# A change to a kernel

A Trainium2 kernel in Tile for eight cores. Each change is traced through the code before it is run; then its result is given, and at the end why.

## The inputs

From the reference program:

~~~python
D_MODEL = 1024
BATCH = 1
SEQ = 1024
DEPTH = 1
HEAD_DIM = 64
N_Q_HEADS = D_MODEL // HEAD_DIM
N_KV_HEADS = 2
GQA_GROUP = N_Q_HEADS // N_KV_HEADS
WINDOW = 128
ATTN_WIDTH = N_Q_HEADS * HEAD_DIM
KV_WIDTH = N_KV_HEADS * HEAD_DIM
N_BUCKETS = 32
MAX_DISTANCE = 128
SGU_WIDTH = D_MODEL
SGU_GROUPS = 8
SGU_GROUP_DIM = SGU_WIDTH // SGU_GROUPS
CHUNK = 128
N_BRANCHES = 2
EPS = 1e-6
NEG_INF = -1e30
SPLITS = (ATTN_WIDTH, KV_WIDTH, KV_WIDTH, ATTN_WIDTH, SGU_WIDTH, SGU_WIDTH, SGU_WIDTH, D_MODEL, D_MODEL)
IN_COLS = 2 * ATTN_WIDTH + 2 * KV_WIDTH + 3 * SGU_WIDTH + N_BRANCHES * D_MODEL
kernel_name = "hybrid_swa_sink_gmlp_gated_block"
_drawn_inputs = setup_float32
def setup_float32(seed: int = 0) -> dict:
    key = jax.random.key(0)
    ks = jax.random.split(key, 16)
    f32 = jnp.float32
    nrm = lambda k, shape, s: jax.random.normal(k, shape, f32) * s
    return {
        "x": nrm(ks[0], (BATCH, SEQ, D_MODEL), 1.0),
        "rel_bias": nrm(ks[1], (N_BUCKETS, N_Q_HEADS), 0.5),
        "pre_norm": 1.0 + nrm(ks[2], (DEPTH, D_MODEL), 0.05),
        "post_norm": 1.0 + nrm(ks[3], (DEPTH, D_MODEL), 0.05),
        "w_in": nrm(ks[4], (DEPTH, D_MODEL, IN_COLS), D_MODEL ** -0.5),
        "sinks": nrm(ks[5], (DEPTH, N_Q_HEADS), 0.5),
        "sgu_ln_g": 1.0 + nrm(ks[6], (DEPTH, SGU_WIDTH), 0.05),
        "sgu_ln_b": nrm(ks[7], (DEPTH, SGU_WIDTH), 0.02),
        "w_spatial": nrm(ks[8], (DEPTH, SGU_GROUPS, CHUNK, CHUNK), CHUNK ** -0.5),
        "b_spatial": 1.0 + nrm(ks[9], (DEPTH, SGU_GROUPS, CHUNK), 0.1),
        "w_branch_a": nrm(ks[10], (DEPTH, ATTN_WIDTH, D_MODEL), ATTN_WIDTH ** -0.5),
        "w_branch_b": nrm(ks[11], (DEPTH, SGU_WIDTH, D_MODEL), SGU_WIDTH ** -0.5),
        "w_out": nrm(ks[12], (DEPTH, D_MODEL, D_MODEL), D_MODEL ** -0.5),
    }
def setup_float32(seed=0):
    import zlib
    import numpy as np
    out = dict(_drawn_inputs(seed))
    spreads = {}
    factors = {'sinks': 8.0, 'sgu_ln_g': 2.929, 'sgu_ln_b': 7.314}
    for name, (base, spread) in spreads.items():
        noise = np.random.default_rng([zlib.crc32(name.encode()), seed]).standard_normal(out[name].shape)
        drawn = base * np.exp(spread * noise) if base else spread * noise
        out[name] = __import__('jax').numpy.asarray(drawn.astype(out[name].dtype))
    for name, factor in factors.items():
        out[name] = (out[name] * factor).astype(out[name].dtype)
    return out
def setup_inputs():
    return {k: jnp.asarray(v).astype(jnp.bfloat16) for k, v in setup_float32(0).items()}
~~~

## The kernel

This version passes the check below.

~~~python
import numpy as np
import ml_dtypes
import concourse.bass as bass
from concourse import mybir
from concourse.libnrt import (
    PhysicalAddress,
    get_dma_mask_from_physical,
    logical_to_physical_core_id,
)
BF = mybir.dt.bfloat16
F32 = mybir.dt.float32
ACT = mybir.ActivationFunctionType
ALU = mybir.AluOpType
EPS = 1e-6
NEG = -1e30
WINDOW = 128
N_BUCKETS = 32
MAX_DISTANCE = 128
ROWS = ("core_a", "core_b")
OFF_Q, OFF_K, OFF_V, OFF_GA, OFF_U, OFF_VB, OFF_GB, OFF_MA, OFF_MB = (
    0, 1024, 1152, 1280, 2304, 3328, 4352, 5376, 6400)
def input_shard_spec():
    return {
        "x": (None, ROWS, None),
        "rel_bias": (None, "hbm"),
        "sinks": (None, "hbm"),
        "sgu_ln_g": (None, "hbm"),
        "sgu_ln_b": (None, "hbm"),
        "w_spatial": (None, "hbm", None, None),
        "b_spatial": (None, "hbm", None),
        "w_branch_a": (None, None, "hbm"),
        "w_branch_b": (None, None, "hbm"),
    }
def _peer(arm, rank):
    base = arm.logical - arm.logical % 8
    phys = logical_to_physical_core_id(base + rank, arm.node_id_4)
    pa = PhysicalAddress.from_phys(phys, arm.node_id_4)
    return pa, get_dma_mask_from_physical(arm.pa.phys, phys)
def _mask_between(arm, src, dst):
    base = arm.logical - arm.logical % 8
    s = logical_to_physical_core_id(base + src, arm.node_id_4)
    d = logical_to_physical_core_id(base + dst, arm.node_id_4)
    return get_dma_mask_from_physical(s, d)
def _bucket(dist):
    max_exact = N_BUCKETS // 2
    large = max_exact + (np.log(np.maximum(dist, max_exact) / max_exact)
                         / np.log(MAX_DISTANCE / max_exact)
                         * (N_BUCKETS - max_exact)).astype(np.int32)
    large = np.minimum(large, N_BUCKETS - 1)
    return np.where(dist < max_exact, dist, large).astype(np.int32)
def _constants():
    bf = ml_dtypes.bfloat16
    t = np.arange(384)
    dist = 255 - t
    ok = (dist >= 0) & (dist < WINDOW)
    buck = _bucket(np.clip(dist, 0, None))
    onehot = np.zeros((33, 384), np.float32)
    onehot[buck[ok], t[ok]] = 1.0
    onehot[32, ~ok] = 1.0
    flags = np.zeros((8, 128), np.float32)
    flags[0:2] = NEG
    return onehot.astype(bf), flags
def kernel(tc, ins, outs):
    nc = tc.nc
    POOL, SP = mybir.EngineType.Pool, mybir.EngineType.SP
    PE, V, S, G = nc.tensor, nc.vector, nc.scalar, nc.gpsimd
    x, w_in, out = ins["x"], ins["w_in"], outs[0]
    onehot_np, flags_np = _constants()
    onehot_d = nc.inline_tensor(onehot_np, name="c_onehot")
    flags_d = nc.inline_tensor(flags_np, name="c_flags")
    scr = nc.dram_tensor("bias_scr", [8, 384], BF)
    pace_d = nc.dram_tensor("pace_scr", [16, 8], BF)
    pace_f = nc.dram_tensor("pace_scr_f", [16, 8], F32)
    tags = {"w_vb": "wA", "w_o": "wA", "w_q": "wB", "w_ba": "wB", "w_u": "wC", "w_mb": "wC"}
    with (
        tc.sbuf_pool(name="sb", bufs=1) as sb,
        tc.sbuf_pool(name="wk", bufs=2) as wk,
        tc.psum_pool(name="ps", bufs=8) as pp,
        tc.manual_schedule(),
    ):
        x_sb = sb.tile([128, 2, 1024], BF, name="x_sb")
        ident = sb.tile([128, 128], BF, name="ident")
        gTr = sb.tile([8, 128], BF, name="gTr")
        rel = sb.tile([128, 8], BF, name="rel")
        onehot = sb.tile([128, 384], BF, name="onehot")
        warm = sb.tile([128, 256], BF, name="warm")
        V.memset(warm[:], 0.0)
        V.memset(rel[:], 0.0)
        V.memset(rel[32:33, :], NEG)
        V.memset(onehot[:], 0.0)
        nc.sync.dma_start(out=x_sb[:, 0, 0:512], in_=x[0, 0:128, 0:512])
        nc.scalar.dma_start(out=x_sb[:, 0, 512:1024], in_=x[0, 0:128, 512:1024])
        nc.gpsimd.dma_start(out=gTr[:], in_=ins["pre_norm"][0, :].rearrange("(k p) -> k p", p=128))
        for h in range(2):
            nc.scalar.dma_start(out=x_sb[:, 1, 512 * h:512 * h + 512], in_=x[0, 128:256, 512 * h:512 * h + 512])
        flip = sb.tile([128, 128], BF, name="flip")
        causal = sb.tile([128, 128], BF, name="causal")
        ones = sb.tile([128, 128], BF, name="ones")
        G.memset(ones[:], 1.0)
        G.affine_select(out=ident[:], in_=ones[:], pattern=[[1, 128]], base=0, channel_multiplier=-1,
                        compare_op=ALU.is_equal, fill=0.0)
        nc.gpsimd.dma_start(out=rel[0:32, :], in_=ins["rel_bias"][:, :])
        nc.gpsimd.dma_start(out=onehot[0:33, :], in_=onehot_d[:, :])
        G.affine_select(out=flip[:], in_=ones[:], pattern=[[1, 128]], base=-127, channel_multiplier=1,
                        compare_op=ALU.is_equal, fill=0.0)
        G.affine_select(out=causal[:], in_=ones[:], pattern=[[1, 128]], base=0, channel_multiplier=-1,
                        compare_op=ALU.is_ge, fill=0.0)
        pid = nc.sync.partition_id()
        half = nc.sync.snap(pid % 2)
        c512 = nc.sync.snap(half * 512)
        r512 = nc.sync.snap(512 - half * 512)
        w_src = w_in[0].rearrange("(k p) c -> p k c", p=128)
        def w_tile(name, width=512):
            return sb.tile([128, 8, width], BF, name=name, tag=tags.get(name, name))
        def load_k(t, off, chunks):
            n = 8 // chunks
            for i in range(chunks):
                nc.sync.dma_start(out=t[:, i * n:(i + 1) * n, :],
                                  in_=w_src[:, i * n:(i + 1) * n, bass.ds(half * 512 + off, 512)])
        def load_c(t, off, width=512, chunks=2, parts=None):
            n = width // chunks
            for i in parts or range(chunks):
                nc.sync.dma_start(out=t[:, :, i * n:(i + 1) * n],
                                  in_=w_src[:, :, bass.ds(half * width + off + i * n, n)])
        def load_rows(t, src):
            for j, off in ((0, c512), (1, r512)):
                nc.sync.dma_start(out=t[:, 4 * j:4 * j + 4, :],
                                  in_=src[0, bass.ds(off, 512), :].rearrange("(k p) c -> p k c", p=128))
        def load(name, shape, src, dtype=BF):
            t = sb.tile(shape, dtype, name=name)
            nc.sync.dma_start(out=t[:], in_=src)
            return t
        w_vb = w_tile("w_vb")
        for k, n in ((0, 1), (1, 1), (2, 2), (4, 2), (6, 2)):
            nc.sync.dma_start(out=w_vb[:, k:k + n, :], in_=w_src[:, k:k + n, bass.ds(half * 512 + OFF_VB, 512)])
        paces = []
        def pace(src):
            i = len(paces)
            paces.append(src)
            nc.sync.dma_start(out=(pace_f if src.dtype == F32 else pace_d)[i:i + 1, 0:src.shape[-1]], in_=src)
        w_ga, w_ma, w_bb = (w_tile(n) for n in ("w_ga", "w_ma", "w_bb"))
        brev = sb.tile([128, 8, 256], BF, name="brev")
        postg = sb.tile([128, 512], BF, name="postg")
        xr = sb.tile([128, 512], BF, name="xr")
        pgq = sb.tile([128, 256], BF, name="pgq")
        epst = sb.tile([128, 1], F32, name="epst")
        G.memset(epst[:], EPS)
        xr2 = sb.tile([128, 2, 256], BF, name="xr2")
        st_own = sb.tile([128, 2, 6], F32, name="st_own")
        st_rem = sb.tile([128, 2, 6], F32, name="st_rem")
        kv_own = sb.tile([128, 2, 192], BF, name="kv_own")
        kv_halo = sb.tile([128, 192], BF, name="kv_halo")
        V.memset(kv_halo[:], 0.0)
        gb_own = sb.tile([128, 4, 256], BF, name="gb_own")
        gb_rem = sb.tile([128, 4, 256], BF, name="gb_rem")
        ga_own = sb.tile([128, 4, 256], BF, name="ga_own")
        ga_rem = sb.tile([128, 4, 256], BF, name="ga_rem")
        blocks = ((0, 128), (128, 64), (192, 64))
        m_own = [sb.tile([128, 4, n] if i == 0 else [128, 2, 4, 32], BF, name=f"m_own{i}") for i, (_, n) in enumerate(blocks)]
        m_rem = [sb.tile([128, 4, n if i == 0 else 32], BF, name=f"m_rem{i}") for i, (_, n) in enumerate(blocks)]
        m_sel = [None] + [sb.tile([128, 4, 32], BF, name=f"m_sel{i}") for i in (1, 2)]
        ss_own = [sb.tile([128, 1], BF if i else F32, name=f"ss_own{i}") for i in range(3)]
        ss_rem = sb.tile([128, 1], F32, name="ss_rem")
        fin = [None] + [sb.tile([128, 256], BF, name=f"fin{i}") for i in (1, 2)]
        allr = [[sb.tile([128, 2, 1024], BF, name=f"allr0{h}") for h in range(2)]]
        for i in (1, 2):
            both = sb.tile([128, 2, 1024], BF, name=f"allr{i}")
            allr.append([both[64 * h:64 * h + 64] for h in range(2)])
        shared = [st_rem, kv_halo, gb_rem, ga_rem, *m_rem, ss_rem, *allr[0], *allr[1], *allr[2]]
        neghalf = sb.tile([128, 2], F32, name="neghalf")
        G.memset(neghalf[:], -0.5)
        scrap = sb.tile([128, 1], F32, name="scrap")
        def rsqrt_pool(dst, src, scale):
            G.tensor_scalar(dst, src, scale, EPS, ALU.mult, ALU.add)
            G.tensor_tensor(dst, dst, neghalf[:, 0:dst.shape[1]], ALU.pow)
        with tc.collective(replica_groups=[list(range(8))], shared_outs=[t[:] for t in shared], sems=10) as cc:
            s_kv, s_p, s_q, s_r, s_o = *cc.sems[0:4], cc.sems[4:10]
            s_st, s_gb, s_ga, s_s = s_p, s_q, s_r, s_q
            s_m = (s_p, s_p, s_r)
            def to_partner(dst, src, sem, first=None):
                for arm in tc.SwitchCoreId([POOL]):
                    if first:
                        first(arm)
                    pa, mask = _peer(arm, (arm.logical % 8) ^ 1)
                    cc.remote_dma(dst, src(1 - arm.logical % 2) if callable(src) else src, remote_sem=sem,
                                  pid=pa.pnc, routing_id=pa.rid, dma_engine_mask=mask)
                cc.wait_inc(sem, 16, acquire=[dst])
            S.activation(scrap[:], warm[:, 0:1], ACT.Gelu)
            wps = pp.tile([128, 512], F32, name="wps", tag="ps")
            for i in range(9):
                PE.matmul(wps[:, 0:256], lhsT=warm[:, 0:128], rhs=warm[:], start=True, stop=True)
            xT = sb.tile([128, 8, 256], BF, name="xT")
            ssq = sb.tile([128, 2], F32, name="ssq")
            rs = sb.tile([128, 2], F32, name="rs")
            diag = sb.tile([128, 2, 128], BF, name="diag")
            gT = sb.tile([128, 8], BF, name="gT")
            ext = sb.tile([8, 384], BF, name="ext")
            def bias_rows():
                eps_ = pp.tile([8, 384], F32, name="eps_", tag="ps")
                PE.matmul(eps_[:], lhsT=rel[:], rhs=onehot[:], start=True, stop=True)
                S.copy(ext[:], eps_[:])
            xps = {}
            for b in range(2):
                sq = wk.tile([128, 1024], BF, name="sq")
                S.activation(sq[:], x_sb[:, b, :], ACT.Square, accum_out=ssq[:, b:b + 1])
                for k4 in range(2):
                    ps = xps[k4, b] = pp.tile([128, 4, 128], BF, name="xps", tag="ps")
                    for k in range(4):
                        kk = 4 * k4 + k
                        PE.transpose(ps[:, k, :], x_sb[:, b, kk * 128:(kk + 1) * 128], ident[:])
                        if b == 0 and kk == 3:
                            gps = pp.tile([128, 8], BF, name="gps", tag="ps")
                            PE.transpose(gps[:], gTr[:], ident[0:8, 0:8])
                            V.tensor_copy(gT[:], gps[:])
            for b in range(2):
                for k4 in range(2):
                    V.tensor_tensor(xT[:, 4 * k4:4 * k4 + 4, b * 128:(b + 1) * 128], xps[k4, b][:],
                                    gT[:, 4 * k4:4 * k4 + 4].unsqueeze(2).to_broadcast([128, 4, 128]), ALU.mult)
            w_u = w_tile("w_u")
            w_kv = w_tile("w_kv", 128)
            w_q = w_tile("w_q")
            w_gb = w_tile("w_gb")
            for k in (0, 4):
                nc.sync.dma_start(out=w_u[:, k:k + 4, 0:256],
                                  in_=w_src[:, k:k + 4, bass.ds(half * 512 + OFF_U, 256)])
            for j, off in ((0, OFF_K), (1, OFF_V)):
                nc.sync.dma_start(out=w_kv[:, :, 64 * j:64 * j + 64], in_=w_src[:, :, bass.ds(half * 64 + off, 64)])
            rsqrt_pool(rs[:], ssq[:], 1.0 / 1024)
            for b in range(2):
                V.tensor_scalar(diag[:, b, :], ident[:], rs[:, b:b + 1], None, ALU.mult)
            rB = sb.tile([128, 256], BF, name="rB")
            hT = sb.tile([128, 8, 256], BF, name="hT")
            vps = [pp.tile([128, 512], F32, name="vps", tag="ps") for _ in range(2)]
            for k in range(0, 8, 2):
                for b in range(2):
                    for kk in (k, k + 1):
                        PE.matmul(vps[b][:], lhsT=xT[:, kk, b * 128:(b + 1) * 128], rhs=w_vb[:, kk, :],
                                  start=kk == 0, stop=kk == 7)
                    if k == 2 and b == 1:
                        bias_rows()
                    if k == 4 and b == 0:
                        rps = pp.tile([128, 256], F32, name="rps", tag="ps")
                        PE.matmul(rps[:], lhsT=ones[:], rhs=diag[:].rearrange("p b f -> p (b f)"),
                                  start=True, stop=True)
                        S.copy(rB[:], rps[:])
                        for k2 in range(0, 8, 2):
                            V.tensor_tensor(hT[:, k2:k2 + 2, :], xT[:, k2:k2 + 2, :],
                                            rB[:].unsqueeze(1).to_broadcast([128, 2, 256]), ALU.mult)
            nc.sync.dma_start(out=scr[:, :], in_=ext[:])
            load_c(w_q, OFF_Q, parts=(0,))
            for k in (0, 4):
                nc.sync.dma_start(out=w_u[:, k:k + 4, 256:512],
                                  in_=w_src[:, k:k + 4, bass.ds(half * 512 + OFF_U + 256, 256)])
            nc.sync.dma_start(out=brev[:], in_=bass.AP(scr, 0, [[1, 128], [384, 8], [1, 256]]))
            sinks = load("sinks", [128, 8], ins["sinks"][0, :].partition_broadcast(128))
            flag = load("flag", [128, 1], flags_d[bass.ds(pid, 1), :].rearrange("a p -> p a"), F32)
            vg = sb.tile([128, 2, 512], BF, name="vg")
            for b in range(2):
                S.activation(vg[:, b, :], vps[b][:], ACT.Gelu, scale=rs[:, b:b + 1])
                V.bn_stats(st_own[:, b, :], vg[:, b, :])
            def proj_pair(w, i, between=None):
                ps = pp.tile([128, 2, 256], F32, name="prj", tag="ps")
                for j in range(2):
                    c = 2 * i + j
                    for k in range(8):
                        PE.matmul(ps[:, j, :], lhsT=w[:, k, c * 128:(c + 1) * 128], rhs=hT[:, k, :],
                                  start=k == 0, stop=k == 7)
                    if j == 0 and between:
                        between()
                return ps
            to_partner(st_rem[:], st_own[:], s_st)
            def load_q1(k):
                nc.sync.dma_start(out=w_q[:, k:k + 4, 256:512],
                                  in_=w_src[:, k:k + 4, bass.ds(half * 512 + OFF_Q + 256, 256)])
            uT = sb.tile([128, 4, 256], BF, name="uT")
            def proj_u(i):
                ps = proj_pair(w_u, i)
                S.activation(uT[:, 2 * i:2 * i + 2, :], ps[:], ACT.Gelu)
            proj_u(0)
            kps = pp.tile([128, 256], F32, name="kps", tag="ps")
            for k in range(8):
                PE.matmul(kps[:], lhsT=w_kv[:, k, :], rhs=hT[:, k, :], start=k == 0, stop=k == 7)
            kvT = sb.tile([128, 2, 128], BF, name="kvT")
            S.copy(kvT[:], kps[:].rearrange("p (b f) -> p b f", b=2))
            for j in range(2):
                V.tensor_copy(kv_own[64 * j:64 * j + 64, :, 0:128], kps[0:64, :].rearrange("p (b f) -> p b f", b=2))
            vvps = pp.tile([128, 2, 128], BF, name="vvps", tag="ps")
            def turn_v():
                for b in range(2):
                    PE.transpose(vvps[:, b, :], kvT[:, b, :], ident[:])
                V.tensor_copy(kv_own[:, :, 128:192], vvps[:, :, 64:128])
            ps = proj_pair(w_q, 0, turn_v)
            load_q1(0)
            pace(kv_own[0:1, 1, 128:136])
            load_q1(4)
            lng = load("lng", [128, 512], ins["sgu_ln_g"][0, :].partition_broadcast(128))
            lnb = load("lnb", [128, 512], ins["sgu_ln_b"][0, :].partition_broadcast(128))
            load_c(w_ga, OFF_GA, parts=(0,))
            load_c(w_ga, OFF_GA, parts=(1,))
            for arm in tc.SwitchCoreId([POOL]):
                me = arm.logical % 8
                if me < 6:
                    pa, mask = _peer(arm, me + 2)
                    cc.remote_dma(kv_halo[:], kv_own[:, 1, :], remote_sem=s_kv, pid=pa.pnc, routing_id=pa.rid,
                                  dma_engine_mask=mask)
                if me >= 2:
                    cc.wait_inc(s_kv, bin(_mask_between(arm, me - 2, me)).count("1"), acquire=[kv_halo[:]])
            qT = sb.tile([128, 4, 256], BF, name="qT")
            S.activation(qT[:, 0:2, ::-1], ps[:], ACT.Copy, scale=0.125)
            wsp = load("wsp", [128, 4, 128], ins["w_spatial"][0].rearrange("g t s -> t g s"))
            load_c(w_gb, OFF_GB, parts=(0,))
            sinkf = sb.tile([128, 8], F32, name="sinkf")
            V.tensor_copy(sinkf[:], sinks[:])
            bias0 = sb.tile([128, 8, 256], BF, name="bias0")
            S.activation(bias0[:, :, 0:128], brev[:, :, 0:128], ACT.Identity, bias=flag[:])
            proj_u(1)
            S.activation(scrap[:], ones[:, 0:1], ACT.Exp)
            load_c(w_gb, OFF_GB, parts=(1,))
            mv = sb.tile([128, 2, 2], F32, name="mv")
            st = sb.tile([128, 2, 12], F32, name="st")
            V.tensor_copy(st[:, :, 0:6], st_own[:])
            V.tensor_copy(st[:, :, 6:12], st_rem[:])
            for b in range(2):
                V.bn_aggr(mv[:, b, :], st[:, b, :])
            lrs = sb.tile([128, 2], F32, name="lrs")
            rsqrt_pool(lrs[:], mv[:, :, 1], 1.0)
            vn = sb.tile([128, 2, 512], BF, name="vn")
            vc = sb.tile([128, 2, 512], BF, name="vc")
            G.tensor_copy(bias0[:, :, 128:256], brev[:, :, 128:256])
            for b in range(2):
                V.tensor_scalar(vc[:, b, :], vg[:, b, :], mv[:, b, 0:1], lrs[:, b:b + 1], ALU.subtract, ALU.mult)
            G.tensor_tensor(vc[:], vc[:], lng[:].unsqueeze(1).to_broadcast([128, 2, 512]), ALU.mult)
            G.tensor_tensor(vn[:], vc[:], lnb[:].unsqueeze(1).to_broadcast([128, 2, 512]), ALU.add)
            ug = sb.tile([128, 4, 256], BF, name="ug")
            ub = sb.tile([128, 4, 256], BF, name="ub")
            sga = sb.tile([128, 4, 256], BF, name="sga")
            def gate_pe(w, i):
                ps = proj_pair(w, i)
                th = wk.tile([128, 2, 256], F32, name="th")
                return ps, th
            def gate_act(pair):
                S.activation(pair[1][:], pair[0][:], ACT.Tanh, scale=0.5)
            def gate_dve(pair, dst):
                V.scalar_tensor_tensor(dst, pair[1][:], 1.0, pair[0][:], ALU.add, ALU.mult)
            def gate_b_dve(pair, i):
                gt = wk.tile([128, 2, 256], BF, name="gt", tag="gt")
                gate_dve(pair, gt[:])
                gs = slice(2 * i, 2 * i + 2)
                V.tensor_tensor(ug[:, gs, :], uT[:, gs, :], gt[:], ALU.mult)
                G.tensor_tensor(ub[:, gs, :].rearrange("p g (n t) -> p g n t", n=2),
                                ug[:, gs, :].rearrange("p g (n t) -> p g n t", n=2),
                                bs_bc[:, gs, :].unsqueeze(2).to_broadcast([128, 2, 2, 128]), ALU.mult)
            scs = {}
            mx = sb.tile([128, 8, 2], F32, name="mx")
            nm = sb.tile([128, 8, 2], F32, name="nm")
            dn = sb.tile([128, 8, 2], F32, name="dn")
            es = sb.tile([128, 8, 2], F32, name="es")
            rr = sb.tile([128, 8, 2], F32, name="rr")
            probs = {}
            def scores(hp):
                pss = [pp.tile([128, 2, 256], F32, name="pss", tag="ps") for _ in range(2)]
                for n in (1, 0):
                    for kb in range(2):
                        for e in range(2):
                            lo = e * 64
                            if n == 0 and kb == 0:
                                rhs = kv_halo[lo:lo + 64, 0:128]
                            else:
                                rhs = kv_own[lo:lo + 64, n - 1 + kb, 0:128]
                            PE.matmul(pss[e][:, n, kb * 128:(kb + 1) * 128],
                                      lhsT=qT[lo:lo + 64, hp, (1 - n) * 128:(2 - n) * 128], rhs=rhs,
                                      start=True, stop=True)
                sc = scs[hp] = wk.tile([128, 2, 2, 256], F32, name="sc", bufs=3)
                return sc, pss
            def row_max(hp, sc, pss):
                hs = slice(2 * hp, 2 * hp + 2)
                for n in (1, 0):
                    for e in range(2):
                        h = 2 * hp + e
                        V.tensor_tensor_reduce(sc[:, e, n, :], pss[e][:, n, :], (bias0, brev)[n][:, h, :], 1.0,
                                               sinkf[:, h:h + 1], ALU.add, ALU.max, mx[:, h, n:n + 1])
                V.tensor_scalar(nm[:, hs, :], mx[:, hs, :], -1.0, None, ALU.mult)
                V.tensor_tensor(es[:, hs, :], nm[:, hs, :],
                                sinkf[:, hs].unsqueeze(2).to_broadcast([128, 2, 2]), ALU.add)
            def exps(hp):
                hs = slice(2 * hp, 2 * hp + 2)
                pr = probs[hp] = wk.tile([128, 4, 256], BF, name="pr")
                S.activation(es[:, hs, :], es[:, hs, :], ACT.Exp)
                for e in range(2):
                    h = 2 * hp + e
                    for n in range(2):
                        S.activation(pr[:, 2 * e + n, :], scs[hp][:, e, n, :], ACT.Exp,
                                     bias=nm[:, h, n:n + 1], accum_out=dn[:, h, n:n + 1])
            def normalise(hp):
                hs = slice(2 * hp, 2 * hp + 2)
                pr = probs[hp]
                pn = wk.tile([128, 4, 256], BF, name="pn")
                V.tensor_tensor(dn[:, hs, :], dn[:, hs, :], es[:, hs, :], ALU.add)
                V.reciprocal(rr[:, hs, :], dn[:, hs, :])
                for e in range(2):
                    for n in range(2):
                        V.tensor_scalar(pn[:, 2 * e + n, :], pr[:, 2 * e + n, :],
                                        rr[:, 2 * hp + e, n:n + 1], None, ALU.mult)
                probs[hp] = pn
            def transpose_p(hp):
                pT = wk.tile([128, 2, 2, 2, 2, 64], BF, name="pT")
                tps = [pp.tile([128, 2, 2, 2, 64], F32, name="tps", tag="ps") for _ in range(2)]
                for e in range(2):
                    for n in range(2):
                        for kb in range(2):
                            for j in range(2):
                                rows = slice(64 - 64 * j, 128 - 64 * j)
                                PE.matmul(tps[j][:, e, n, kb, :],
                                          lhsT=probs[hp][rows, 2 * e + n, kb * 128:(kb + 1) * 128],
                                          rhs=flip[rows, 64 * j:64 * j + 64], start=True, stop=True)
                for j in range(2):
                    S.copy(pT[:, j], tps[j][:])
                probs[hp] = pT
            def attend(hp):
                pT = probs[hp]
                ops_ = pp.tile([128, 256], F32, name="ops_", tag="ps")
                for n in range(2):
                    for kb in range(2):
                        vsrc = kv_halo[:, 128:192] if (n == 0 and kb == 0) else kv_own[:, n - 1 + kb, 128:192]
                        for e in range(2):
                            PE.matmul(ops_[e * 64:(e + 1) * 64, n * 128:(n + 1) * 128], lhsT=vsrc,
                                      rhs=pT[:, :, e, n, kb, :], start=kb == 0, stop=kb == 1)
                return lambda: V.tensor_tensor(ga_own[:, hp, :], ops_[:], sga[:, hp, :], ALU.mult)
            tA = sb.tile([128, 2, 4, 128], F32, name="tA")
            tB = sb.tile([128, 2, 4, 128], F32, name="tB")
            def merge_gate(w, t, b, between=None):
                ps = pp.tile([128, 4, 128], F32, name="mps", tag="ps")
                for c in range(4):
                    for k in range(8):
                        PE.matmul(ps[:, c, :], lhsT=w[:, k, c * 128:(c + 1) * 128],
                                  rhs=hT[:, k, b * 128:(b + 1) * 128], start=k == 0, stop=k == 7)
                    if c == 1 and between:
                        between()
                S.activation(t[:, b], ps[:], ACT.Tanh, scale=0.5)
            def half_sum(ps, w, src, r0, n, j, slots=(0, 1, 2, 3)):
                for c in range(4):
                    for k in range(4):
                        PE.matmul(ps[:, slots[c], :], lhsT=w[:, 4 * j + k, c * 128:(c + 1) * 128],
                                  rhs=src[:, k, r0:r0 + n], start=j == 0 and c == 0 and k == 0,
                                  stop=j == 1 and c == 3 and k == 3)
            def branch(w, own, rem, r0, n):
                ps = pp.tile([128, 4, n], F32, name="yps", tag="ps")
                half_sum(ps, w, own, r0, n, 0)
                half_sum(ps, w, rem, r0, n, 1)
                return ps
            def branch_b(i):
                r0, n = blocks[i]
                ls = slice(r0 % 128, r0 % 128 + n)
                ps = branch(w_bb, gb_own, gb_rem, r0, n)
                mb = wk.tile([128, 4, n], BF, name="mb", tag="mb")
                V.scalar_tensor_tensor(mb[:], tB[:, r0 // 128, :, ls], 1.0, ps[:], ALU.add, ALU.mult)
                return mb
            def branch_a(i, mb, first=None):
                r0, n = blocks[i]
                ls = slice(r0 % 128, r0 % 128 + n)
                ps = branch(w_ba, ga_own, ga_rem, r0, n)
                ma = wk.tile([128, 4, n], BF, name="ma", tag="ma")
                V.scalar_tensor_tensor(ma[:], tA[:, r0 // 128, :, ls], 1.0, ps[:], ALU.add, ALU.mult)
                if i == 0:
                    V.tensor_tensor(m_own[i][:], ma[:], mb[:], ALU.add)
                    to_partner(m_rem[i][:], m_own[i][:], s_m[i])
                else:
                    V.tensor_tensor(m_own[i][:], *(t[:].rearrange("p k (c r) -> p c k r", c=2) for t in (ma, mb)),
                                    ALU.add)
                    to_partner(m_rem[i][:], lambda c: m_own[i][:, c], s_m[i], first)
                    V.tensor_copy(m_sel[i][:].unsqueeze(1), m_own[i][:, bass.ds(half_v, 1)])
            ops = {}
            def square_sum(i, ps, width):
                sq = wk.tile([128, width], BF, name="osq", tag="osq")
                S.activation(sq[:], ps[:], ACT.Square, scale=0.25 / 32, accum_out=ss_own[i][:])
                to_partner(ss_rem[:], ss_own[i][:], s_s)
            def out_wide():
                ps = ops[0] = pp.tile([128, 512], F32, name="outps", tag="ps")
                for k in range(8):
                    src = m_own[0] if k < 4 else m_rem[0]
                    PE.matmul(ps[:], lhsT=src[:, k % 4, :], rhs=w_o[:, k, 0:512], start=k == 0, stop=k == 7)
                square_sum(0, ps, 512)
            def out_part(i, j):
                if j == 0:
                    ops[i] = pp.tile([128, 256], F32, name="outq", tag="ps")
                src = (m_sel, m_rem)[j][i]
                for k in range(4):
                    for q in range(4):
                        PE.matmul(ops[i][32 * q:32 * q + 32, :], lhsT=src[:, k, :],
                                  rhs=w_o[:, 4 * j + k, 256 * q:256 * q + 256],
                                  start=j == 0 and k == 0, stop=j == 1 and k == 3)
            def squares(i):
                sq = wk.tile([128, 256], BF, name="sq")
                with nc.allow_low_precision(reason="four bf16 partial sums, added in f32"):
                    S.activation(sq[:], ops[i][:], ACT.Square, scale=0.25 / 32, accum_out=ss_own[i][:])
            def total(i):
                tot = pp.tile([128, 1], F32, name="tot", tag="ps")
                PE.matmul(tot[:], lhsT=sel, rhs=ss_own[i][:], start=True, stop=True)
                return tot
            def finish_half(i, tot):
                og = wk.tile([128, 256], F32, name="ogq")
                V.scalar_tensor_tensor(og[:], ops[i][:], 0.25, pgq[:], ALU.mult, ALU.mult)
                sd = wk.tile([128, 1], F32, name="sd")
                S.activation(sd[:], tot[:], ACT.Sqrt, bias=epst[:])
                ors = wk.tile([128, 1], F32, name="ors")
                V.reciprocal(ors[:], sd[:])
                V.scalar_tensor_tensor(fin[i][:], og[:], ors[:], xr2[:, i - 1, :], ALU.mult, ALU.add)
            def finish_wide():
                og = wk.tile([128, 512], F32, name="og", bufs=1)
                V.scalar_tensor_tensor(og[:], ops[0][:], 0.25, postg[:], ALU.mult, ALU.mult)
                ors = wk.tile([128, 1], F32, name="ors0")
                se = wk.tile([128, 1], F32, name="se")
                G.tensor_scalar(se[:], ss_own[0][:], EPS, None, ALU.add)
                G.tensor_tensor(ors[:], se[:], ss_rem[:], ALU.add)
                G.tensor_tensor(ors[:], ors[:], neghalf[:, 0:1], ALU.pow)
                V.scalar_tensor_tensor(allr[0][0][:, 0, 0:512], og[:], ors[:], xr[:], ALU.mult, ALU.add)
            def send_wide(arm):
                me = arm.logical % 8
                if me:
                    pa, mask = _peer(arm, 0)
                    r, c = me >> 1, me & 1
                    cc.remote_dma(allr[0][r // 2][:, r % 2, c * 512:(c + 1) * 512], allr[0][0][:, 0, 0:512],
                                  remote_sem=s_o[r // 2],
                                  pid=pa.pnc, routing_id=pa.rid, dma_engine_mask=mask)
            def write_wide(r2):
                for arm in tc.SwitchCoreId([POOL, SP]):
                    if arm.logical % 8 == 0:
                        n = sum(bin(_mask_between(arm, s, 0)).count("1")
                                for s in range(max(1, 4 * r2), 4 * r2 + 4))
                        cc.wait_inc(s_o[r2], n, acquire=[allr[0][r2][:]])
                        nc.sync.dma_start(
                            out=out[0].rearrange("(r b p) f -> b p r f", b=2, p=128)[0, :, 2 * r2:2 * r2 + 2, :],
                            in_=allr[0][r2][:])
            def gather_halves():
                for arm in tc.SwitchCoreId([POOL]):
                    me = arm.logical % 8
                    if me == 0:
                        place_half(1, G, (0, 1))
                    else:
                        pa, mask = _peer(arm, 0)
                        for i in (1, 2):
                            sem = s_q if i == 1 and me == 1 else s_o[2 * i + me // 4]
                            pieces = []
                            for q in range(4):
                                col = 256 * (q ^ (2 * (me % 2)))
                                dst = allr[i][me // 4][32 * (me % 2):32 * (me % 2) + 32, me // 2 % 2, col:col + 256]
                                pieces.append(([bass.Src(fin[i][32 * q:32 * q + 32, :])],
                                               [bass.Dst(dst, rid=pa.rid, pnc=pa.pnc, write_sem=sem.sem)]))
                            cc.remote_dma_fused([bass.RemoteDMATransfer(dma_engine_mask=mask, pieces=pieces)])
            def place_half(i, engine, qs=range(4)):
                for q in qs:
                    (S.copy if engine is S else engine.tensor_copy)(allr[i][0][0:32, 0, 256 * q:256 * q + 256], fin[i][32 * q:32 * q + 32, :])
            def write_halves():
                for arm in tc.SwitchCoreId([POOL, SP]):
                    if arm.logical % 8 == 0:
                        for i, r0, r1, sem in ((1, 0, 1, s_q), (1, 1, 2, s_o[2]),
                                               (1, 2, 4, s_o[3]),
                                               (2, 0, 2, s_o[4]), (2, 2, 4, s_o[5])):
                            src = allr[i][r0 // 2][:, r0 % 2:r0 % 2 + r1 - r0]
                            n = sum(bin(_mask_between(arm, s, 0)).count("1") for s in range(max(1, 2 * r0), 2 * r1))
                            cc.wait_inc(sem, n, acquire=[src])
                            dst = out[0].rearrange("(r b p) f -> b p r f", b=4, p=64)[i + 1]
                            (G if (i, r0) == (1, 1) else nc.sync).dma_start(out=dst[:, r0:r1], in_=src)
            def mix(after):
                mps = [pp.tile([128, 2, 2, 128], F32, name="mixps", tag="ps") for _ in range(2)]
                for i, ps in enumerate(mps):
                    for j in range(2):
                        g = 2 * i + j
                        for n in range(2):
                            PE.matmul(ps[:, j, n, :], lhsT=vn[:, n, g * 128:(g + 1) * 128], rhs=wmT[:, g, :],
                                      start=True, stop=True)
                gms = []
                for i, ps in enumerate(mps):
                    gm = wk.tile([128, 2, 256], BF, name="gm", tag="gt")
                    gms.append(gm)
                    V.tensor_tensor(gm[:], ps[:].rearrange("p j n t -> p j (n t)"),
                                    ug[:, 2 * i:2 * i + 2, :], ALU.mult)
                after()
                for i, gm in enumerate(gms):
                    V.tensor_tensor(gb_own[:, 2 * i:2 * i + 2, :], gm[:], ub[:, 2 * i:2 * i + 2, :], ALU.add)
                to_partner(gb_rem[:], gb_own[:], s_gb)
            w_ba = w_tile("w_ba")
            w_mb = w_tile("w_mb")
            w_o = sb.tile([128, 8, 1024], BF, name="w_o")
            s0 = scores(0)
            s1 = scores(1)
            row_max(0, *s0)
            exps(0)
            row_max(1, *s1)
            psq = proj_pair(w_q, 1)
            ga0 = gate_pe(w_ga, 0)
            gate_act(ga0)
            load_c(w_mb, OFF_MB)
            bs_bc = load("bs_bc", [128, 4, 128], ins["b_spatial"][0].partition_broadcast(128))
            exps(1)
            V.tensor_scalar(qT[:, 2:4, ::-1], psq[:], 0.125, None, ALU.mult)
            normalise(0)
            gate_dve(ga0, sga[:, 0:2, :])
            ga1 = gate_pe(w_ga, 1)
            gate_act(ga1)
            load_c(w_ma, OFF_MA)
            load_rows(w_bb, ins["w_branch_b"])
            s2 = scores(2)
            normalise(1)
            gate_dve(ga1, sga[:, 2:4, :])
            row_max(2, *s2)
            transpose_p(0)
            gb0 = gate_pe(w_gb, 0)
            gate_act(gb0)
            transpose_p(1)
            s3 = scores(3)
            wps2 = pp.tile([128, 4, 128], BF, name="wps2", tag="ps")
            for g in range(4):
                PE.transpose(wps2[:, g, :], wsp[:, g, :], ident[:])
            wmT = sb.tile([128, 4, 128], BF, name="wmT")
            V.tensor_tensor(wmT[:], wps2[:], causal[:].unsqueeze(1).to_broadcast([128, 4, 128]), ALU.mult)
            exps(2)
            row_max(3, *s3)
            normalise(2)
            gate_b_dve(gb0, 0)
            gb1 = gate_pe(w_gb, 1)
            load_rows(w_ba, ins["w_branch_a"])
            gate_act(gb1)
            exps(3)
            merge_gate(w_mb, tB, 0)
            attend(0)()
            gate1 = attend(1)
            normalise(3)
            gate_b_dve(gb1, 1)
            transpose_p(2)
            mix(gate1)
            merge_gate(w_ma, tA, 0, lambda: transpose_p(3))
            attend(2)()
            attend(3)()
            to_partner(ga_rem[:], ga_own[:], s_ga)
            pace(ga_own[0:1, 3, 0:8])
            for j, off in ((0, c512), (1, r512)):
                nc.sync.dma_start(out=w_o[:, 4 * j:4 * j + 4, 0:512], in_=ins["w_out"][
                    0, bass.ds(off, 512), bass.ds(c512, 512)].rearrange("(k p) c -> p k c", p=128))
            nc.sync.dma_start(out=postg[:], in_=ins["post_norm"][0, bass.ds(c512, 512)].partition_broadcast(128))
            nc.sync.dma_start(out=xr[:], in_=x[0, 0:128, bass.ds(c512, 512)])
            merge_gate(w_mb, tB, 1)
            mb0 = branch_b(0)
            branch_a(0, mb0)
            pace(m_own[0][0:1, 0, 0:8])
            for j, off in ((0, c512), (1, r512)):
                nc.sync.dma_start(out=w_o[:, 4 * j:4 * j + 4, 512:1024], in_=ins["w_out"][
                    0, bass.ds(off, 512), bass.ds(r512, 512)].rearrange("(k p) c -> p k c", p=128))
            for q in range(4):
                col = (c512, r512)[q // 2] + 256 * (q % 2)
                nc.sync.dma_start(out=pgq[32 * q:32 * q + 32, :],
                                  in_=ins["post_norm"][0, bass.ds(col, 256)].partition_broadcast(32))
                nc.sync.dma_start(out=xr2[32 * q:32 * q + 32, :, :], in_=x[0, 128:256, bass.ds(col, 256)].rearrange(
                    "(i r) f -> r i f", i=2)[bass.ds(half * 32, 32)])
            merge_gate(w_ma, tA, 1, out_wide)
            pid_v = V.partition_id()
            half_v = V.snap(pid_v % 2)
            sel = sb.tile([128, 4, 32], BF, name="sel")
            sel_f = sb.tile([128, 32], F32, name="sel_f")
            V.tensor_reduce(out=sel_f[:], in_=ident[:].rearrange("p (a j) -> p j a", a=4), op=ALU.add,
                            axis=mybir.AxisListType.X)
            V.tensor_copy(sel[:], sel_f[:].unsqueeze(1).to_broadcast([128, 4, 32]))
            sel = sel[:].rearrange("p a j -> p (a j)")
            S.activation(scrap[:], ones[:, 0:1], ACT.Sqrt)
            finish_wide()
            branch_a(1, branch_b(1), send_wide)
            branch_a(2, branch_b(2))
            pace(m_own[2][0:1, 0, 0, 0:8])
            write_wide(0)
            out_part(1, 0)
            out_part(1, 1)
            squares(1)
            write_wide(1)
            out_part(2, 0)
            t1 = total(1)
            finish_half(1, t1)
            out_part(2, 1)
            squares(2)
            t2 = total(2)
            finish_half(2, t2)
            place_half(1, S, (2, 3))
            gather_halves()
            place_half(2, V)
            write_halves()
~~~

## The check

Each version is built for the chip and then run in the instruction-level simulator with its race detector on. The run must end, and the outputs must be finite and agree with the reference within bounds. A version can fail by a data race, a semaphore race, a deadlock, NaN or inf, wrong values, a read of memory that it has not written, or a refusal by the build. The simulator fills memory that was never written with NaN and refuses most reads of bytes that still belong to an earlier tile. Tile gives a tile its slot at its first write; tiles of one tag take their slots in the order in which the code first writes them, while other ready work may be reordered; a deadlock over slots is found when the kernel is built. The race detector takes semaphore waits and drains, with what follows from them, as order. Queue order serves between TensorE's matmuls and transposes, except in the row-tile case below; on another engine it does not order a compute instruction's write after an earlier compute instruction's read, whatever the distance. It also counts as data races, when nothing orders them, two engines on one PSUM bank and 32-partition quadrant, reads included; two matmuls from different row tiles of one tiling mode into one bank and quadrant; and two Pool instructions in which different Q7 cores both read or both write the same 16 partitions, the cores being counted from each operand's start partition. A wait on an engine's compute instruction covers its earlier compute instructions. Most reads of SBUF or PSUM bytes last written under another tensor's name are refused, padding included.

## Change 1, to the kernel above

~~~diff
--- before.py
+++ after.py
@@ -428,13 +428,13 @@
                 return lambda: V.tensor_tensor(ga_own[:, hp, :], ops_[:], sga[:, hp, :], ALU.mult)
             tA = sb.tile([128, 2, 4, 128], F32, name="tA")
             tB = sb.tile([128, 2, 4, 128], F32, name="tB")
-            def merge_gate(w, t, b, between=None):
+            def merge_gate(w, t, b, between=None, at=1):
                 ps = pp.tile([128, 4, 128], F32, name="mps", tag="ps")
                 for c in range(4):
                     for k in range(8):
                         PE.matmul(ps[:, c, :], lhsT=w[:, k, c * 128:(c + 1) * 128],
                                   rhs=hT[:, k, b * 128:(b + 1) * 128], start=k == 0, stop=k == 7)
-                    if c == 1 and between:
+                    if c == at and between:
                         between()
                 S.activation(t[:, b], ps[:], ACT.Tanh, scale=0.5)
             def half_sum(ps, w, src, r0, n, j, slots=(0, 1, 2, 3)):
@@ -510,10 +510,13 @@
                 V.scalar_tensor_tensor(og[:], ops[0][:], 0.25, postg[:], ALU.mult, ALU.mult)
                 ors = wk.tile([128, 1], F32, name="ors0")
                 se = wk.tile([128, 1], F32, name="se")
-                G.tensor_scalar(se[:], ss_own[0][:], EPS, None, ALU.add)
-                G.tensor_tensor(ors[:], se[:], ss_rem[:], ALU.add)
-                G.tensor_tensor(ors[:], ors[:], neghalf[:, 0:1], ALU.pow)
-                V.scalar_tensor_tensor(allr[0][0][:, 0, 0:512], og[:], ors[:], xr[:], ALU.mult, ALU.add)
+                sdw = wk.tile([128, 1], F32, name="sdw")
+                V.tensor_scalar(se[:], ss_own[0][:], EPS, None, ALU.add)
+                S.activation(sdw[:], ss_rem[:], ACT.Sqrt, bias=se[:])
+                def last():
+                    V.reciprocal(ors[:], sdw[:])
+                    V.scalar_tensor_tensor(allr[0][0][:, 0, 0:512], og[:], ors[:], xr[:], ALU.mult, ALU.add)
+                return last
             def send_wide(arm):
                 me = arm.logical % 8
                 if me:
@@ -652,7 +655,7 @@
                                   in_=ins["post_norm"][0, bass.ds(col, 256)].partition_broadcast(32))
                 nc.sync.dma_start(out=xr2[32 * q:32 * q + 32, :, :], in_=x[0, 128:256, bass.ds(col, 256)].rearrange(
                     "(i r) f -> r i f", i=2)[bass.ds(half * 32, 32)])
-            merge_gate(w_ma, tA, 1, out_wide)
+            merge_gate(w_ma, tA, 1, out_wide, 2)
             pid_v = V.partition_id()
             half_v = V.snap(pid_v % 2)
             sel = sb.tile([128, 4, 32], BF, name="sel")
@@ -662,9 +665,13 @@
             V.tensor_copy(sel[:], sel_f[:].unsqueeze(1).to_broadcast([128, 4, 32]))
             sel = sel[:].rearrange("p a j -> p (a j)")
             S.activation(scrap[:], ones[:, 0:1], ACT.Sqrt)
-            finish_wide()
-            branch_a(1, branch_b(1), send_wide)
-            branch_a(2, branch_b(2))
+            last = finish_wide()
+            branch_a(1, branch_b(1))
+            mb2 = branch_b(2)
+            last()
+            for arm in tc.SwitchCoreId([POOL]):
+                send_wide(arm)
+            branch_a(2, mb2)
             pace(m_own[2][0:1, 0, 0, 0:8])
             write_wide(0)
             out_part(1, 0)
~~~

### Trace

1. The hunks in order.
- `merge_gate` gains `at=1`; the callback fires after column block `at`. It touches the `mps` bank and whatever PSUM tile the callback opens.
- `finish_wide`: three Pool operations on `se`, `ors` become a Vector `tensor_scalar` and a Scalar `Sqrt` into new `sdw` (pool `wk`, [128,1] f32). Reciprocal and the `allr` write move into `last`, which is returned.
- `merge_gate(w_ma, tA, 1, out_wide, 2)`: `out_wide` moves from after c=1 to after c=2.
- Tail: `send_wide` leaves `branch_a(1)`'s switch and gets its own, after `last()`, between `branch_b(2)` and `branch_a(2)`. It touches `allr[0]`, `s_o[0]`, `s_o[1]`.

2. Does the new parameter disturb other callers? `merge_gate(w_ma, tA, 0, lambda: transpose_p(3))` takes at=1 as before. The two `w_mb` calls have `between=None`, so `c == at and between` is false. The changed call binds `between=out_wide`, `at=2`. c=0, 1 run 8 matmuls each, c=2 runs 8 and stops, `out_wide` runs 8 matmuls into `outps`, then c=3 runs. No accumulation group of `mps` is open across the callback, and `outps` has another bank, so c=3's `start` clears only bits of its own bank, where groups 0 to 2 are complete.

3. PSUM slots. First writes remain `mps`, `outps`, then `yps` four times, `outq` and so on: the same sequence over the 8 slots. `outps` is last read by `og` (Vector) and by `Square` (Scalar), both still placed before `branch_b(1)`. `mps` is released by the Tanh, which stands after `Square` on the Scalar queue, as before. `Square` needs only `outps`; Tanh needs c=3, which the PE issues after `out_wide`. No slot waits on a later instruction of its own chain.

4. Operands of the new arithmetic. `V.tensor_scalar(se[:], ss_own[0][:], EPS, None, ALU.add)`: `ss_own[0]` is F32 since i=0, in SBUF, start partition 0. `S.activation(sdw[:], ss_rem[:], ACT.Sqrt, bias=se[:])`: a [128,1] f32 pointer bias, the same form as `bias=flag[:]`. The Trainium skill's ScalarE page gives func(scale*in+bias), so sdw = sqrt(ss_rem + ss_own + EPS). The old code formed (ss_own + EPS + ss_rem)^-0.5, and `V.reciprocal` of `sdw` gives that. EPS enters once. The `Square` scale 0.25/32 squares to 0.0625/1024, so the sum over both cores is the mean over 1024 columns. A table Sqrt error of tens of ULP is far below bf16; `finish_half` already takes that route.

5. Who writes each input before its first read? `ss_own[0]` comes from the `accum_out` in `square_sum`; `ss_rem` from the partner's remote DMA, taken in by `cc.wait_inc(sem, 16, acquire=[dst])`. The old reader was on Pool; the new one is on Scalar. Could Scalar overtake the wait? `acquire=[ss_rem]` ties the tile to the wait, and the tile is read by name, so a wait crosses engines just as PE reads `m_rem[0]` in `out_wide`. `se` is written by Vector before the Scalar read, with a tracked dependency. `sdw` is written before `V.reciprocal`, and `ors` is written there first and read next.

6. Slots in `wk`. `sdw`, `se` and `ors0` are each used once, two slots, tiny growth. `og` has bufs=1 and lives until `last`, longer than before; `finish_half` uses `ogq`, so nobody wants its slot. Tag `mb`: mb0, mb1, mb2 in that order over two slots; mb2's slot needs mb0 dead, read in `branch_a(0)`. Tag `ma` keeps its order.

7. Is there a deadlock over Pool? The Pool order is now: send ss, wait `s_q`; send m1, wait `s_p`; send wide; send m2, wait `s_r`; then the waits of `write_wide`. The m1 send waits on Vector's `m_own[1]`, which comes before `last` on Vector. The wide send waits on `last`, which waits on Scalar's `sdw`, which waits on `ss_rem`: a Pool wait already behind. The m2 send waits on Vector's add after `last`. Scalar's queue before `sdw` holds the Tanh and dummy Sqrt only. Each core's m1 wait needs the partner's m1 send, whose ancestors are earlier than that partner's own m1 wait. No cycle appears.

8. Semaphore reuse with the removed Pool reads. `s_p` carries st, m0, m1, 16 each. Could the partner's m1 increment meet this core's wait for m0? The partner's m1 send follows on its Pool its ss wait, and this core's ss comes out of `out_wide`, which reads `m_rem[0]` after the m0 wait. That chain lies in `square_sum`, untouched; the removed Pool reads carried none of it. `s_q` carries gb, ss and, on core 0, core 1's i=1 piece. Core 1 sends that after its m1 wait, met by core 0's m1 send, which follows core 0's ss wait on Pool. `s_r`: ga, then m2. The partner's m2 send follows m1 receipt, far after this core's ga wait. `s_o[0]` and `s_o[1]` are incremented only by the wide pieces, `s_o[2]` to `s_o[5]` only by halves.

9. Wide data. For me=1: r=0, c=1, into `allr[0][0][:, 0, 512:1024]`; me=3: r=1, c=1; me=7: r=3, into `allr[0][1][:, 1, 512:1024]`. Core 0 writes 0:512 of row 0 itself, disjoint from all. On senders the source is written by `last()` just before the new switch, so the remote DMA reads after a tracked write. Core 0's SP DMA in `write_wide(0)` comes after both `last()` and the acquire. Core 0's arm of the new switch has no body; `write_wide` already leaves seven arms empty.

10. `branch_a(1, ...)` with `first=None` skips the callback, and the slice `m_own[1][:, c]` and the `m_sel` copy with `half_v` are as before. The count in `write_wide` still matches one send per core.

11. Forecast: the change should pass. The riskiest new access is Scalar's read of `ss_rem`, which lost the Pool queue in front of it; `cc.wait_inc(sem, 16, acquire=[dst])` closes it. Next is the later `send_wide`, closed by `last()` standing before it and by the unchanged ss exchange in `square_sum`.

Verdict before the run: it passes the check (chance of passing: 88 in 100).

### Result

The version failed with a semaphore race.

~~~text
concourse.bass_interp.WorkerRaceCondition: Worker process crashed during simulation: 1 (exit code 1), 2 (exit code 1), 7 (exit code 1), 8 (exit code 1)
Worker 1 raised bass_rust.SemaphoreRace: core 1 (I-4449) increments semaphore 102:collective_1_88 from 32 to 48 and is ordered neither after PE (I-8723)'s wait for it >= 32 nor after core 1 (I-3280) (incremented it to 32), which that wait counted: on hardware it may land first and be what that wait saw instead.
(The other workers' errors are in this exception's `raised`, and on stderr.)
~~~

## Trying a fix

Core 1's I-4449 raises semaphore 102 from 32 to 48, ordered neither after PE's I-8723 wait for 32 nor after I-3280. PE waits for 32 only on `s_p` (st 16, m0 32, m1 48), so 102 is likely `s_p`: m1 against `out_wide`'s read of `m_rem[0]`. `cc.wait_inc` holds no Pool, so step 8's link is absent. Formerly Pool's reads of `ss_rem` and, through `first`, the `allr` write stood before m1. Now only Scalar and `last` await ss; m1's send needs just `m_own[1]`. A repair can put an `ss_rem` reader ahead of m1. Vector's sum does: its `m_own[1]` write comes later and the send waits for that. This also orders core 0's ss wait on `s_q` before core 1's i=1 piece.

~~~diff
--- before.py
+++ after.py
@@ -512,6 +512,6 @@
                 se = wk.tile([128, 1], F32, name="se")
                 sdw = wk.tile([128, 1], F32, name="sdw")
-                V.tensor_scalar(se[:], ss_own[0][:], EPS, None, ALU.add)
-                S.activation(sdw[:], ss_rem[:], ACT.Sqrt, bias=se[:])
+                V.tensor_tensor(se[:], ss_own[0][:], ss_rem[:], ALU.add)
+                S.activation(sdw[:], se[:], ACT.Sqrt, bias=epst[:])
                 def last():
                     V.reciprocal(ors[:], sdw[:])
~~~

Vector now waits for ss before `m_own[1]`. The partner's ss follows its `out_wide` and thus its wait for 32, so m1's increment is ordered after that wait. The ss send needs nothing behind this core's Vector wait, so no cycle arises. EPS still enters once, through `epst`, and tile order is unchanged. The remaining risk is a second fault in the later wide send, but `last()` precedes it and `s_o` is separate; that weighs little. Chance of passing: 90 in 100.

The patched version passed the check.

The run bears out that the added Vector wait orders the reported increment, and the checker found no other race in the patched version; it was not run on a chip. "PE waits for 32 only on `s_p`" is false: PE also waits for 32 on `s_r`, for `m_rem[2]`; only `s_p` then rises to 48. The fault is cured. Vector's work for m1 no longer overlaps the ss exchange; a Pool read of `ss_rem` before m1 would also serve.

## Why change 1 failed

The deciding rule, settled from the tools' source: another core's increment outside a `>=` wait's count is safe only when ordered after that wait or after the increments that it counted. Here the declared `cc.wait_inc` for ss orders nothing ahead of the m1 send until an access of its buffer executes. Before the change that access was `G.tensor_tensor(ors[:], se[:], ss_rem[:], ALU.add)`, on the queue that sends m1.

On a chip nothing printed shows m0 still in flight when m1 leaves, a column block, `out_wide` and two branches later, so only the checker objects; the Trainium skill's hazard of a shared DMA semaphore needs both in flight.

The trace in hindsight. Step 8 went wrong: "The partner's m1 send follows on its Pool its ss wait". It took the declared wait as a Pool instruction, and so concluded that "the removed Pool reads carried none of it". Listing what Pool executes before the m1 send, after the diff removes the `G.` lines, leaves no reader of `ss_rem`; `m_own[1]` comes behind the sender's own `out_wide`, not behind the peer's. Step 7's "a Pool wait already behind" rests on the same error, though its finding of no deadlock stands. Its list of Scalar's queue before `sdw` also leaves out the `Square` of `square_sum`, harmlessly, since that waits only on `out_wide`.

Step 8's `s_q` argument is false too. Core 1's i=1 piece needs `fin[1]`, hence core 0's m1, which in the failing version no longer follows core 0's read of `ss_rem`. That is likely a second race, not run separately; the patched version orders it as well, since core 0's Vector reads `ss_rem` before it writes `m_own[1]`.

Step 8's `s_r` line, "The partner's m2 send follows m1 receipt", errs in the same way: `m_rem[1]` is first read in `out_part(1, 1)`, behind the matmuls that m2 needs. Its conclusion holds by another path: the partner's m2 follows its `out_wide`, which waited for this core's m0, sent after this core's read of `ga_rem`.

Step 5 was right about the data: `acquire=[dst]` orders Scalar's read.

To carry over. When a change moves or drops an access of a remotely written buffer that later sends came behind, do not count on a `cc.wait_inc` like those here, without `block_collective=True`, to hold the later sends itself; look for a later access of that buffer that stands ahead of them. Retrace for every reused semaphore what puts the next peer increment after the previous wait, or after the increments which that wait counted.
